# A change to a kernel

A Trainium2 kernel in Tile for eight cores. Each change is traced through the code before it is run; then its result is given, and at the end why.

## The inputs

From the reference program:

~~~python
D_MODEL = 1024
BATCH = 1
SEQ = 1024
DEPTH = 1
HEAD_DIM = 64
N_ATTN_HEADS = 16
D_ATTN = N_ATTN_HEADS * HEAD_DIM
N_RWKV_HEADS = D_MODEL // HEAD_DIM
D_RWKV = N_RWKV_HEADS * HEAD_DIM
ROPE_DIM = HEAD_DIM // 4
ROPE_THETA = 500000.0
DILATED_GROUPS = ((128, 1), (512, 4), (2048, 16))
BLOCK = 128
DECAY_LORA = 64
ICLR_LORA = 64
GATE_LORA = 128
D_FF = -(-8 * D_MODEL // (3 * 256)) * 256
RMS_EPS = 1e-6
GN_EPS = 64e-5
N_BRANCHES = 2
D_SHIFTED = 3 * D_RWKV + DECAY_LORA + ICLR_LORA + GATE_LORA
D_IN_PROJ = 3 * D_ATTN + D_SHIFTED + N_BRANCHES * D_MODEL
kernel_name = "hybrid_dilated_attn_rwkv7_block"
_drawn_inputs = setup_float32
def setup_float32(seed: int = 0) -> dict:
    key = jax.random.key(0)
    ks = jax.random.split(key, 22)
    f32 = jnp.float32
    L = DEPTH
    def nrm(k, shape, scale):
        return jax.random.normal(k, shape, f32) * scale
    return {
        "x": nrm(ks[0], (BATCH, SEQ, D_MODEL), 1.0),
        "norm_mix_g": 1.0 + nrm(ks[1], (L, D_MODEL), 0.02),
        "w_in": nrm(ks[2], (L, D_MODEL, D_IN_PROJ), D_MODEL ** -0.5),
        "shift_mu": jax.random.uniform(ks[3], (L, D_SHIFTED), f32),
        "decay_w0": jax.random.uniform(ks[4], (L, D_RWKV), f32, -6.0, 1.0),
        "decay_w2": nrm(ks[5], (L, DECAY_LORA, D_RWKV), 0.1 * DECAY_LORA ** -0.5),
        "iclr_a0": nrm(ks[6], (L, D_RWKV), 0.1),
        "iclr_a2": nrm(ks[7], (L, ICLR_LORA, D_RWKV), 0.1 * ICLR_LORA ** -0.5),
        "gate_g2": nrm(ks[8], (L, GATE_LORA, D_RWKV), GATE_LORA ** -0.5),
        "k_k": 0.85 + nrm(ks[9], (L, D_RWKV), 0.02),
        "k_a": 1.0 + nrm(ks[10], (L, D_RWKV), 0.02),
        "r_k": nrm(ks[11], (L, N_RWKV_HEADS, HEAD_DIM), 0.1),
        "ln_x_w": 1.0 + nrm(ks[12], (L, D_RWKV), 0.02),
        "ln_x_b": nrm(ks[13], (L, D_RWKV), 0.02),
        "proj_attn": nrm(ks[14], (L, D_ATTN, D_MODEL), D_ATTN ** -0.5),
        "proj_rwkv": nrm(ks[15], (L, D_RWKV, D_MODEL), D_RWKV ** -0.5),
        "w_out": nrm(ks[16], (L, D_MODEL, D_MODEL), D_MODEL ** -0.5),
        "norm_ffn_g": 1.0 + nrm(ks[17], (L, D_MODEL), 0.02),
        "ffn_w_gate": nrm(ks[18], (L, D_MODEL, D_FF), D_MODEL ** -0.5),
        "ffn_w_up": nrm(ks[19], (L, D_MODEL, D_FF), D_MODEL ** -0.5),
        "ffn_w_down": nrm(ks[20], (L, D_FF, D_MODEL), D_FF ** -0.5),
        "norm_final_g": 1.0 + nrm(ks[21], (D_MODEL,), 0.02),
    }
def setup_float32(seed=0):
    import zlib
    import numpy as np
    out = dict(_drawn_inputs(seed))
    spreads = {}
    factors = {'norm_mix_g': 4.18,
     'decay_w2': 64.0,
     'iclr_a0': 4.132,
     'iclr_a2': 4.331,
     'k_k': 200.0,
     'k_a': 8.0,
     'ln_x_w': 200.0,
     'ln_x_b': 200.0,
     'norm_ffn_g': 31.512,
     'norm_final_g': 20.729}
    for name, (base, spread) in spreads.items():
        noise = np.random.default_rng([zlib.crc32(name.encode()), seed]).standard_normal(out[name].shape)
        drawn = base * np.exp(spread * noise) if base else spread * noise
        out[name] = __import__('jax').numpy.asarray(drawn.astype(out[name].dtype))
    for name, factor in factors.items():
        out[name] = (out[name] * factor).astype(out[name].dtype)
    return out
def setup_inputs():
    return {k: jnp.asarray(v).astype(jnp.bfloat16) for k, v in setup_float32(0).items()}
~~~

## The kernel

This version passes the check below. Parts that the changes do not touch are left out, as marked.

~~~python
from collections import deque
from contextlib import ExitStack
import ml_dtypes
import numpy as np
import concourse.bass as bass
from concourse import mybir
from concourse.kernels.custom_comms.mesh import (
    tile_mesh_allgather_device,
    tile_mesh_alltoall_device,
)
F32 = mybir.dt.float32
BF = mybir.dt.bfloat16
OP = mybir.AluOpType
AF = mybir.ActivationFunctionType
AX = mybir.AxisListType
EIGHT = ("core_a", "core_b", "hbm")
GROUPS = [list(range(8))]
DECAY = float(np.exp(-0.5))
BIG = -1.0e30
T = 1024
NFF = 22
def input_shard_spec():
    row = (None, EIGHT)
    return {
        "x": (None, EIGHT, None),
        "decay_w2": (None, None, EIGHT),
        "iclr_a2": (None, None, EIGHT),
        "gate_g2": (None, None, EIGHT),
        "decay_w0": row,
        "iclr_a0": row,
        "k_k": row,
        "k_a": row,
        "ln_x_w": row,
        "ln_x_b": row,
        "r_k": (None, EIGHT, None),
    }
def _count(d):
    return (
        ((d >= 0) & (d <= 128)).astype(np.float32)
        + ((d >= 0) & (d <= 512) & (d % 4 == 0))
        + ((d >= 0) & (d % 16 == 0))
    )
# ... lines 43 to 47 left out
    stack_i = (pl[:, None] == i64[None]).astype(np.float32)
    stack_c = stack_i - 1.0 / 64
# ... lines 50 to 76 left out
    col = np.arange(T)
# ... lines 78 to 83 left out
def kernel(tc, ins, outs):
    nc = tc.nc
    pe, dve, act, pool, sp = nc.tensor, nc.vector, nc.scalar, nc.gpsimd, nc.sync
# ... lines 87 to 93 left out
    cp = stack.enter_context(tc.sbuf_pool(name="cst", bufs=1))
    tp = stack.enter_context(tc.sbuf_pool(name="tmp", bufs=2))
# ... lines 96 to 100 left out
    BANKS = {"r0": 2, "r1": 2, "f": 2, "a": 2}
    def order_after(later, earlier):
        tc.add_manual_dep(
            later.ins,
            earlier.ins.name,
            mybir.DependencyInfo(mybir.DependencyClass.NoSync, mybir.DependencyReason.DATA),
            reason="activation table order",
        )
    HF = range(2)
    sw = [prep.tile([128, 512], F32, name=f"sw{i}") for i in HF]
    S = [prep.tile([128, 512], F32, name=f"S{i}") for i in HF]
    hm = [prep.tile([128, 4, 128], BF, name=f"hm{i}") for i in HF]
    def bank(tag, name):
        return pp.tile([128, 512], F32, name=name, tag=tag, bufs=BANKS[tag])
    def cv(ap):
        return ap.rearrange("p (c t) -> p c t", t=64)
    def tv(ap):
        return ap.rearrange("p (a b) -> p a b", b=128)
    def flat(ap):
        return ap.rearrange("p a b -> p (a b)")
    def bc(ap, shape):
        return ap.to_broadcast(shape)
    x_own = cp.tile([128, T], BF, name="x_own")
    sp.dma_start(out=x_own[:], in_=ins["x"][0])
    rowsA = cp.tile([8, 128], BF, name="rowsA")
    sp.dma_start(out=rowsA[:], in_=ins["norm_mix_g"][0].rearrange("(a b) -> a b", b=128))
    cs = cp.tile([128, csmall.shape[1]], BF, name="cs")
    sp.dma_start(out=cs[:], in_=csmall_d[:, :])
    w_in = ins["w_in"][0].rearrange("(k p) c -> p k c", p=128)
    wl = prep.tile([128, 8, 256], BF, name="wl", tag="w4")
    sp.dma_start(out=wl[:], in_=w_in[:, :, 6144:6400])
    def gate(dst, src):
        dve.tensor_copy(dst, src)
    def load_cols(name, off, n=128, after=None):
        w = prep.tile([128, 8, n], BF, name=name, tag=f"w{n // 64}", bufs=(4 if n == 128 else 1))
        if after is not None:
            gate(w[0:1, 0, 0:1], after)
        sp.dma_start(out=w[:], in_=w_in[:, :, bass.ds(pid * n + off, n)])
        return w
    rows = cp.tile([32, 128], BF, name="rows")
# ... lines 141 to 144 left out
    )
    def row(q, i, n, ap):
        q.dma_start(out=rows[i : i + n, :], in_=ap)
    row(act, 19, 2, ins["shift_mu"][0, 3072:3328].rearrange("(a b) -> a b", b=128))
# ... lines 149 to 158 left out
    w2p = cp.tile([128, 128], BF, name="w2p")
    a2p = cp.tile([128, 128], BF, name="a2p")
    g2 = cp.tile([128, 128], BF, name="g2")
    dve.memset(w2p[64:128, :], 0.0)
    dve.memset(a2p[0:64, :], 0.0)
    sp.dma_start(out=w2p[0:64, :], in_=ins["decay_w2"][0])
    sp.dma_start(out=a2p[64:128, :], in_=ins["iclr_a2"][0])
    sp.dma_start(out=g2[:], in_=ins["gate_g2"][0])
    off = 0
    def take(n):
        nonlocal off
        v = cs[:, off : off + n]
        off += n
        return v
    ident = take(128)
    stack_i, stack_c, m_strict, m_incl, m1t = (take(64) for _ in range(5))
# ... lines 175 to 178 left out
    mhalf = cp.tile([128, 1], F32, name="mhalf")
    pool.memset(mhalf[:], -0.5)
    last_square, last_pow = [], []
    def rstd_of(halves, name):
        ss = []
        for i, src in enumerate(halves):
            junk = tp.tile([128, T // len(halves)], BF, name=f"{name}_j{i}", tag="junk", bufs=1)
            s_ = cp.tile([128, 1], F32, name=f"{name}_ss{i}")
            last_square[:] = [act.activation(junk[:], src, AF.Square, accum_out=s_[:])]
            ss.append(s_)
        ms = cp.tile([128, 1], F32, name=name + "_ms")
        dve.tensor_scalar(ms[:], ss[0][:], 1.0 / T, 1e-6, OP.mult, OP.add)
        for s_ in ss[1:]:
            m2 = cp.tile([128, 1], F32, name=name + "_ms2")
            dve.scalar_tensor_tensor(m2[:], s_[:], 1.0 / T, ms[:], OP.mult, OP.add)
            ms = m2
        rs = cp.tile([128, 1], F32, name=name + "_rs")
        last_pow[:] = [pool.tensor_tensor(rs[:], ms[:], mhalf[:, 0:1], OP.pow)]
        return rs
    def norm_T(halves, rs, gcols, dst, name):
        for hf in range(2):
            h = tp.tile([128, 512], BF, name=f"{name}_h{hf}", tag="t1", bufs=4)
            dve.tensor_scalar(h[:], halves[hf], rs[:, 0:1], None, OP.mult)
            ps = bank(f"r{hf}", f"{name}_p{hf}")
            for k in range(4):
                pe.matmul(
                    ps[:, 128 * k : 128 * k + 128], lhsT=h[:, 128 * k : 128 * k + 128], rhs=ident, start=True, stop=True
                )
            dve.tensor_tensor(dst[hf], tv(ps[:]), bc(gcols(hf).unsqueeze(2), [128, 4, 128]), OP.mult)
# ... lines 208 to 212 left out
    gmix = cp.tile([128, 8], F32, name="gmix")
    dve.tensor_copy(gmix[:], vga[:, 0:8])
    hT = [prep.tile([128, 8, 4, 128], BF, name=f"hT{i}") for i in range(2)]
    def two(p, name, shape=(128, 512), dt=BF, tag=None, bufs=None):
        kw = {} if tag is None else {"tag": tag, "bufs": bufs}
        return [p.tile(list(shape), dt, name=f"{name}{hf}", **kw) for hf in HF]
    zeroed = []
    def new_bd(name, eng):
        ts = two(core, name, (128, 8, 128))
        for t_ in ts:
            for ap in (t_[0:64, :, 64:128], t_[64:128, :, 0:64]):
                z = eng.memset(ap, 0.0)
                if eng is pool:
                    zeroed.append(z)
        return ts
    def c3(name, p=core):
        return two(p, name, (128, 8, 64))
    vps = bank("f", "vps")
    pe.matmul(vps[:, 0:32], lhsT=rows[:], rhs=ident[0:32, 0:32], start=True, stop=True)
    vec = cp.tile([128, 32], F32, name="vec")
    dve.tensor_copy(vec[:], vps[:, 0:32])
    omu = cp.tile([128, 5], F32, name="omu")
    dve.tensor_scalar(omu[:], vec[:, 16:21], -1.0, 1.0, OP.mult, OP.add)
    nkk = cp.tile([128, 2], F32, name="nkk")
    dve.tensor_scalar(nkk[:, 0:1], vec[:, 23:24], -1.0, None, OP.mult)
    dve.tensor_scalar(nkk[:, 1:2], vec[:, 24:25], -1.0, 1.0, OP.mult, OP.add)
    cbias = cp.tile([128, 2], F32, name="cbias")
    dve.memset(cbias[:, 0:1], 20.0 * float(np.log(2.0)))
    dve.memset(cbias[:, 1:2], 64e-5)
    def col(i):
        return vec[:, i : i + 1]
    norm_T(xh, rs1, lambda hf: gmix[:, 4 * hf : 4 * hf + 4], [t[:] for t in hm], "n1")
    bdb, bda, bdA, bdT0 = (new_bd(n, dve) for n in ("bdb", "bda", "bdA", "bdT0"))
    bdk, bdv, bdAk, bdP, bdVc = (new_bd(n, pool) for n in ("bdk", "bdv", "bdAk", "bdP", "bdVc"))
    smask = core.tile([128, 512], BF, name="smask")
    zeroed.append(pool.memset(smask[:], 1.0))
    pool.memset(cv(smask[:])[:, :, 0:1], 0.0)
    k_s, r_s, v_s = two(prep, "k_s"), two(core, "r_s"), two(core, "v_s")
    a_s, g_s = two(prep, "a_s"), two(core, "g_s")
    Pi, Pib, un, kkp, kka, km = (two(prep, n) for n in ("Pi", "Pib", "un", "kkp", "kka", "km"))
    P = two(core, "P", (128, 8, 66))
    rt, at, dpc, bv = c3("rt"), c3("at"), c3("dpc"), two(core, "bv")
    for hf in HF:
        pool.memset(P[hf][:, :, 0:1], 1.0)
    ms_ = {n: tp.tile([128, T + 2], BF, name="m" + n, tag="m" + n, bufs=1) for n in "kr"}
# ... lines 258 to 260 left out
    QA = [core.tile([128, T], BF, name=f"QA{h}") for h in range(2)]
    KA = [core.tile([128, T], BF, name=f"KA{h}") for h in range(2)]
    VA = core.tile([128, 8, 2, 66], BF, name="VA")
    ones = cp.tile([128, 128], BF, name="ones")
# ... lines 265 to 269 left out
    gtr = cp.tile([128, 8, 256], BF, name="gtr")
    obr = cp.tile([128, 8, 128], BF, name="obr")
    oar = cp.tile([128, 8, 128], BF, name="oar")
# ... lines 273 to 286 left out
    lora = prep.tile([128, 8, 258], BF, name="lora")
    lm = cp.tile([128, 258], BF, name="lm")
    lmu = cp.tile([128, 2, 130], BF, name="lmu")
# ... lines 290 to 312 left out
    for z in zeroed:
        tc.add_manual_dep(
# ... lines 315 to 318 left out
        )
    def proj_part(ps, w, c0, hf, ks):
        for k in ks:
            pe.matmul(
                tv(ps[:]),
                lhsT=w[:, k, c0 : c0 + 128],
                rhs=hT[k // 4][:, 4 * hf : 4 * hf + 4, k % 4, :],
                start=(k == 0),
                stop=(k == 7),
            )
    def mix(m, ps, j, dst, hf):
        o = 512 * hf
        act.activation(m[:, o + 1 : o + 513], ps[:], AF.Identity, scale=col(16 + j))
        dve.scalar_tensor_tensor(dst[:], ps[:], omu[:, j : j + 1], m[:, o : o + 512], OP.mult, OP.add)
    def lin(w, rhs, tag, name):
        ps = bank(tag, name)
        pe.matmul(tv(ps[:]), lhsT=w, rhs=rhs, start=True, stop=True)
        return ps
    def bd_parts(t_):
        return t_[0:64, :, 0:64], t_[64:128, :, 64:128]
    def bd_copy(dst, src3, e0, e1):
        d0, d1 = bd_parts(dst)
        e0(d0, src3[0:64])
        e1(d1, src3[64:128])
    vcp, acp, pcp = dve.tensor_copy, act.copy, pool.tensor_copy
    def c8(lhs, rhs, ps, start=True):
        v = cv(ps[:])
        for c in range(8):
            pe.matmul(v[:, c, :], lhsT=lhs[:, c, :], rhs=rhs(c), start=start, stop=(start or c == 7))
    def of(t_):
        return lambda c: t_[:, c, :]
    def mask8(m):
        return bc(m.unsqueeze(1), [128, 8, 64])
    att, sec, pend = deque(), deque(), []
    def flush():
        while pend:
            pend.pop(0)()
    def fill(t, qs=None):
        for q in qs or (sec, att):
            while t > 0 and q:
                cost, mm, ev = q.popleft()
                mm()
                flush()
                if ev:
                    pend.append(ev)
                t -= cost
    def unit_proj(w, c0, hf, name, ev):
        box = []
        def mm(ks):
            def go():
                if not box:
                    box.append(bank("a", name))
                proj_part(box[0], w(), c0, hf, ks)
            return go
        for q in range(4):
            att.append((0.53, mm(range(2 * q, 2 * q + 2)), (lambda: ev(box[0])) if q == 3 else None))
    wbox = {}
    def unit_rope(n, hf, dst):
        s_ = slice(512 * hf, 512 * hf + 512)
        qc = tp.tile([128, 512], BF, name=f"{n}c{hf}", tag="qc", bufs=2)
        qs = tp.tile([128, 512], BF, name=f"{n}s{hf}", tag="qs", bufs=2)
        def ev(ps):
            qb = tp.tile([128, 512], BF, name=f"{n}b{hf}", tag="qb")
            act.copy(qb[:], ps[:])
            dve.tensor_tensor(qc[:], qb[:], cosf[:, s_], OP.mult)
            dve.tensor_tensor(qs[:], qb[:], sinf[:, s_], OP.mult)
        unit_proj(lambda: wbox[n], 0, hf, f"p{n}{hf}", ev)
        box = []
        def rot_mm():
            box.append(bank("a", f"p{n}2{hf}"))
            pe.matmul(box[0][:], lhsT=ident, rhs=qc[:], start=True, stop=False)
            pe.matmul(box[0][:], lhsT=rot, rhs=qs[:], start=False, stop=True)
        def rot_ev():
            act.copy(dst[0][0:64, s_], box[0][0:64, :])
            act.copy(dst[1][0:64, s_], box[0][64:128, :])
        return (0.53, rot_mm, rot_ev)
    def unit_va(hf):
        box = []
        def mm(b):
            def go():
                if not box:
                    box.append(bank("a", f"vap{hf}"))
                for k in range(8):
                    pe.matmul(
                        box[0][:, 128 * b : 128 * b + 128],
                        lhsT=hT[k // 4][:, 4 * hf + b, k % 4, :],
                        rhs=wbox["va"][:, k, :],
                        start=(k == 0),
                        stop=(k == 7),
                    )
            return go
        def ev():
            act.copy(VA[:, 4 * hf : 4 * hf + 4, :, 0:64], box[0][:].rearrange("p (b h d) -> p b h d", b=4, h=2))
        for b in range(4):
            att.append((0.53, mm(b), ev if b == 3 else None))
    gts = prep.tile([128, 8, 2, 128], BF, name="gts")
    rots = []
    for n, dst in (("q", QA), ("k", KA)):
        for hf in HF:
# ... lines 418 to 424 left out
        for hf in HF:
# ... lines 426 to 432 left out
    def send_gates():
        flush()
        tile_mesh_alltoall_device(tc, gtr[:], gts[:].rearrange("p s b t -> p s (b t)"), replica_groups=GROUPS)
    att.append((0.0, send_gates, None))
    lazy = {}
    def stream(p, ap, shape, name):
        w = p.tile(shape, BF, name=name, tag="wstream")
        sp.dma_start(out=w[:], in_=ap)
        return w
    def kview(name):
        return ins[name][0].rearrange("(k p) c -> p k c", p=128)
    def open_released():
        nonlocal right
        right.close()
        right = ExitStack()
        pr2 = right.enter_context(tc.sbuf_pool(name="pr2", bufs=1, side="right", reuse_waits="tile"))
        wR = right.enter_context(tc.sbuf_pool(name="wR", bufs=5, side="right", reuse_waits="tile"))
        lazy["wR"] = wR
        for n in ("proj_rwkv", "proj_attn"):
# ... lines 452 to 455 left out
        lazy["gfin"] = pr2.tile([128, T], BF, name="gfin")
        sp.dma_start(out=lazy["gfin"][:], in_=ins["norm_final_g"][:].unsqueeze(0).to_broadcast([128, T]))
        for h in range(2):
            lazy[f"PT{h}"] = pr2.tile([128, 36, 128], BF, name=f"PT{h}")
        lazy["oTok"] = pr2.tile([128, 8, 128], BF, name="oTok")
        lazy["oaT"] = pr2.tile([128, 8, 128], BF, name="oaT")
    att.append((0.0, open_released, None))
    def unit_max(h, b, D, mx, mx2):
        n = 128 * (b + 1)
        for s0 in range(0, n, 512):
            s1 = min(n, s0 + 512)
            box = []
            def mm(s0=s0, s1=s1, box=box):
                box.append(bank("a", "psc"))
                pe.matmul(
                    box[0][:, 0 : s1 - s0],
                    lhsT=QA[h][0:64, 128 * b : 128 * b + 128],
                    rhs=KA[h][0:64, s0:s1],
                    start=True,
                    stop=True,
                )
            def ev(s0=s0, s1=s1, box=box):
                junk = tp.tile([128, 512], BF, name="mjunk", tag="mjunk", bufs=1)
                dve.tensor_tensor_reduce(
                    junk[:, 0 : s1 - s0],
                    box[0][:, 0 : s1 - s0],
                    mbias[:, T - n + s0 : T - n + s1],
                    1.0,
                    -3.0e38,
                    OP.add,
                    OP.max,
                    mx[:, b : b + 1] if s0 == 0 else mx2[:, b - 4 : b - 3],
                )
                if s1 == n:
                    if b >= 4:
                        dve.tensor_tensor(mx[:, b : b + 1], mx[:, b : b + 1], mx2[:, b - 4 : b - 3], OP.max)
                    dve.tensor_scalar(D[:, b, :], ident, mx[:, b : b + 1], -1.0, OP.mult, OP.mult)
            att.append(((s1 - s0) / 1950.0, mm, ev))
    def unit_negmax(h, hf, D):
        box = []
        def mm():
            box.append(bank("a", "pmr"))
            pe.matmul(box[0][:], lhsT=ones[:], rhs=flat(D[:, 4 * hf : 4 * hf + 4, :]), start=True, stop=True)
        att.append((0.26, mm, lambda: act.copy(QA[h][64:65, 512 * hf : 512 * hf + 512], box[0][64:65, :])))
    base = [sum(8 - j for j in range(kb)) for kb in range(8)]
    def unit_exp(h, kb):
        n = T - 128 * kb
        for s0 in range(0, n, 512):
            s1 = min(n, s0 + 512)
            box = []
            def mm(s0=s0, s1=s1, box=box):
                box.append(bank("a", "psT"))
                pe.matmul(
                    box[0][:, 0 : s1 - s0],
                    lhsT=KA[h][:, 128 * kb : 128 * kb + 128],
                    rhs=QA[h][:, 128 * kb + s0 : 128 * kb + s1],
                    start=True,
                    stop=True,
                )
            def ev(s0=s0, s1=s1, box=box):
                dst = flat(lazy[f"PT{h}"][:, base[kb] + s0 // 128 : base[kb] + s1 // 128, :])
                act.activation(dst, box[0][:, 0 : s1 - s0], AF.Exp, scale=0.125)
                dve.tensor_tensor(dst, dst, mcnt[:, s0:s1], OP.mult)
            att.append(((s1 - s0) / 1950.0, mm, ev))
    def unit_pv(h, hf):
        box = []
        def mm(bb):
            def go():
                if not box:
                    box.append(bank("a", "po"))
                b = 4 * hf + bb
                for kb in range(b + 1):
                    pe.matmul(
                        box[0][:, 65 * bb : 65 * bb + 65],
                        lhsT=lazy[f"PT{h}"][:, base[kb] + b - kb, :],
                        rhs=VA[:, kb, h, 0:65],
                        start=(kb == 0),
                        stop=(kb == b),
                    )
            return go
        def ev():
            pv = box[0][:, 0:260].rearrange("p (b d) -> p b d", d=65)
            rec = tp.tile([128, 4, 1], F32, name="rec", tag="rec")
            dve.reciprocal(rec[:], pv[:, :, 64:65])
            dve.tensor_tensor(
                lazy["oTok"][:, 4 * hf : 4 * hf + 4, 64 * h : 64 * h + 64],
                pv[:, :, 0:64],
                bc(rec[:], [128, 4, 64]),
                OP.mult,
            )
        for bb in range(4):
            att.append((0.035 * (4 * hf + bb + 1), mm(bb), ev if bb == 3 else None))
    def unit_oT(hf):
        box = []
        def mm():
            box.append(bank("a", "ot"))
            for b in range(4):
                pe.matmul(
                    box[0][:, 128 * b : 128 * b + 128],
                    lhsT=lazy["oTok"][:, 4 * hf + b, :],
                    rhs=ident,
                    start=True,
                    stop=True,
                )
        att.append((0.26, mm, lambda: lazy.update(last=act.copy(lazy["oaT"][:, 4 * hf : 4 * hf + 4, :], tv(box[0][:])))))
    Ds = []
    for h in range(2):
        D = tp.tile([128, 8, 128], BF, name=f"D{h}", tag="D", bufs=2)
        mx = cp.tile([128, 8], F32, name=f"mx{h}")
        mx2 = cp.tile([128, 4], F32, name=f"mx2{h}")
        Ds.append(D)
        for b in range(8):
            unit_max(h, b, D, mx, mx2)
        if h == 0:
            for hf in HF:
                unit_negmax(0, hf, D)
    for kb in range(8):
        unit_exp(0, kb)
    for hf in HF:
        unit_negmax(1, hf, Ds[1])
    for kb in range(4):
        unit_exp(1, kb)
    for hf in HF:
        unit_pv(0, hf)
    for kb in range(4, 8):
        unit_exp(1, kb)
    for hf in HF:
        unit_pv(1, hf)
    for hf in HF:
        unit_oT(hf)
# ... lines 586 to 589 left out
    pr = [bank("a", f"pr{hf}") for hf in HF]
    early, rest = range(0, 4), range(4, 8)
    for w, pss in ((wk, pk), (wr, pr)):
        for hf in HF:
            proj_part(pss[hf], w, 0, hf, early)
    for hf in HF:
        proj_part(pk[hf], wk, 0, hf, rest)
    after = hT[0][0:1, 0, 0, 0:1]
    wv = load_cols("wv", 5120, after=after)
    wbox["q"] = load_cols("wq", 0, after=after)
    cb = prep.tile([128, 2, T], BF, name="cb")
    gate(cb[0:1, 0, 0:1], after)
    sp.dma_start(out=cb[:], in_=cbig_d[:, 0 : 2 * T].rearrange("p (a b) -> p a b", b=T))
# ... lines 603 to 613 left out
    cm = core.tile([128, 2, T], BF, name="cm")
    gate(cm[0:1, 0, 0:1], lora[0:1, 0, 0:1])
    sp.dma_start(out=cm[:], in_=cbig_d[:, 2 * T : 4 * T].rearrange("p (a b) -> p a b", b=T))
    mbias, mcnt = cm[:, 0, :], cm[:, 1, :]
    def lo(hf, b, ps_=slice(0, 128)):
        return lora[ps_, 4 * hf : 4 * hf + 4, 128 * b : 128 * b + 128]
    for hf in HF:
        act.activation(lo(hf, 0, slice(0, 64)), lo(hf, 0, slice(0, 64)), AF.Tanh)
    for hf in HF:
# ... lines 623 to 625 left out
    for hf in HF:
# ... lines 627 to 633 left out
    for hf in HF:
# ... lines 635 to 638 left out
    pv = [bank(f"r{hf}", f"pv{hf}") for hf in HF]
    proj_part(pv[0], wv, 0, 0, range(4))
    nps = [lin(headones, tv(sq[hf][:]), "f", f"nps{hf}") for hf in HF]
    for hf in HF:
# ... lines 643 to 647 left out
    for hf in HF:
        dve.tensor_scalar(un[hf][:], k_s[hf][:], nkk[:, 0:1], None, OP.mult)
    for hf in HF:
# ... lines 651 to 654 left out
    for hf in HF:
        act.activation(ms_["r"][:, 512 * hf + 1 : 512 * hf + 513], pr[hf][:], AF.Identity, scale=col(16))
        for q, d in enumerate(bd_parts(bdb[hf])):
            hs = slice(64 * q, 64 * q + 64)
            dve.tensor_tensor(d, cv(kka[hf][:])[hs], cv(Pib[hf][:])[hs], OP.mult)
    for hf in HF:
        dve.scalar_tensor_tensor(
            r_s[hf][:], pr[hf][:], omu[:, 0:1], ms_["r"][:, 512 * hf : 512 * hf + 512], OP.mult, OP.add
        )
        act.activation(ms_["v"][:, 512 * hf + 1 : 512 * hf + 513], pv[hf][:], AF.Identity, scale=col(18))
    bdT = [bdT0, bda]
    At = c3("At")
    Tt = two(core, "Tt", (128, 8, 64), tag="Tt", bufs=4)
    Tn = two(core, "Tn", (128, 8, 64), tag="Tn", bufs=4)
    X = two(core, "X", (128, 8, 128))
    Vc, Bh, Rb, Rk = c3("Vc"), c3("Bh"), c3("Rb"), c3("Rk")
    bdB, bdK = bdv, bdb
    pAt = []
    for hf in HF:
        pAt.append(bank(f"r{hf}", f"pAt{hf}"))
        c8(bdb[hf], of(at[hf]), pAt[hf])
    for hf in HF:
        dve.tensor_tensor(At[hf][:], cv(pAt[hf][:]), mask8(m_strict), OP.mult)
        bd_copy(bdA[hf], At[hf][:], acp, pcp)
        dve.tensor_tensor(Tt[hf][:], At[hf][:], mask8(m1t), OP.mult)
        dve.tensor_tensor(Tt[hf][:], Tt[hf][:], mask8(stack_i), OP.add)
        bd_copy(bdT[0][hf], Tt[hf][:], vcp, vcp)
    for hf in HF:
        act.activation(Pi[hf][:], S[hf][:], AF.Exp, scale=DECAY)
        pool.tensor_tensor(dpc[hf][:], mask8(stack_i), bc(P[hf][:, :, 64:65], [128, 8, 64]), OP.mult)
        dve.tensor_scalar(km[hf][:], a_s[hf][:], col(24), nkk[:, 1:2], OP.mult, OP.add)
        dve.tensor_tensor(km[hf][:], km[hf][:], k_s[hf][:], OP.mult)
    for hf in HF:
        dve.scalar_tensor_tensor(
            v_s[hf][:], pv[hf][:], omu[:, 2:3], ms_["v"][:, 512 * hf : 512 * hf + 512], OP.mult, OP.add
        )
        bd_copy(bdv[hf], cv(v_s[hf][:]), acp, pcp)
        dve.tensor_tensor(rt[hf][:], cv(r_s[hf][:]), P[hf][:, :, 1:65], OP.mult)
        d0, d1 = bd_parts(bdk[hf])
        dve.tensor_tensor(d0, cv(km[hf][:])[0:64], cv(Pi[hf][:])[0:64], OP.mult)
        pool.tensor_tensor(d1, cv(km[hf][:])[64:128], cv(Pi[hf][:])[64:128], OP.mult)
    def simple(tag_name, mmf, evf, cost=0.27):
        box = []
        def mm():
            box.append(bank("f", tag_name))
            mmf(box[0])
        sec.append((cost, mm, lambda: evf(box[0])))
    def ev_ak(hf):
        def ev(ps):
            for q, d in enumerate(bd_parts(bdAk[hf])):
                hs = slice(64 * q, 64 * q + 64)
                dve.tensor_tensor(d, cv(ps[:])[hs], bc(m_strict[hs].unsqueeze(1), [64, 8, 64]), OP.mult)
        return ev
    def secondary(hf):
        def ev_vc(ps):
            act.copy(Vc[hf][:], cv(ps[:]))
            bd_copy(bdVc[hf], Vc[hf][:], pcp, pcp)
        def ev_bh(ps):
            act.copy(Bh[hf][:], cv(ps[:]))
            bd_copy(bdB[hf], Bh[hf][:], pcp, pcp)
        simple("pXa", lambda ps: c8(bda[hf], lambda c: stack_i, ps), lambda ps: act.copy(X[hf][:, :, 0:64], cv(ps[:])))
        simple("pVc", lambda ps: c8(bdv[hf], lambda c: stack_c, ps), ev_vc)
        simple("pAk", lambda ps: c8(bdk[hf], of(at[hf]), ps), ev_ak(hf))
        simple("pBh", lambda ps: c8(bdb[hf], of(dpc[hf]), ps), ev_bh)
        simple(
            "pRb",
            lambda ps: c8(bdb[hf], of(rt[hf]), ps),
            lambda ps: dve.tensor_tensor(Rb[hf][:], cv(ps[:]), mask8(m_incl), OP.mult),
        )
    def secondary2(hf):
        simple("pXv", lambda ps: c8(bdAk[hf], of(Vc[hf]), ps), lambda ps: act.copy(X[hf][:, :, 64:128], cv(ps[:])))
        simple("pKh", lambda ps: c8(bdk[hf], of(dpc[hf]), ps), lambda ps: bd_copy(bdK[hf], cv(ps[:]), acp, acp))
        simple(
            "pRk",
            lambda ps: c8(bdk[hf], of(rt[hf]), ps),
            lambda ps: dve.tensor_tensor(Rk[hf][:], cv(ps[:]), mask8(m_incl), OP.mult),
        )
    def secondary3(hf):
        pb = tp.tile([128, 512], BF, name=f"pb{hf}", tag="t1", bufs=4)
        def pre():
            dve.scalar_tensor_tensor(pb[:], r_s[hf][:], col(27), km[hf][:], OP.mult, OP.mult)
        def mm(ps):
            pe.matmul(ps[:], lhsT=headones, rhs=pb[:], start=True, stop=True)
        sec.insert(len(sec) - 4, (0.0, pre, None))
        simple("bps", mm, lambda ps: dve.tensor_tensor(bv[hf][:], ps[:], v_s[hf][:], OP.mult))
        simple(
            "pg",
            lambda ps: pe.matmul(tv(ps[:]), lhsT=g2[:], rhs=lo(hf, 1), start=True, stop=True),
            lambda ps: act.copy(g_s[hf][:], ps[:]),
        )
    for hf in HF:
        secondary(hf)
    for hf in HF:
        secondary2(hf)
    for hf in HF:
        secondary3(hf)
    fill(2.1, (att,))
    for hf in HF:
        ps = bank(f"r{hf}", f"pTn{hf}")
        c8(bdT[0][hf], lambda c: stack_i, ps)
        act.copy(Tn[hf][:], cv(ps[:]))
        fill(0.5)
    todo = []
    for L in range(5):
        Q, n2, t2, pq = [], [], [], []
        for hf in HF:
            pq.append(bank(f"r{hf}", "pQ"))
            c8(bdA[hf], of(Tn[hf]), pq[hf])
        for hf in HF:
            q_ = core.tile([128, 8, 64], BF, name=f"Q{L}{hf}", tag="Q", bufs=2)
            dve.tensor_tensor(q_[:], cv(pq[hf][:]), mask8(lev[L]), OP.mult)
            bd_copy(bdP[hf], q_[:], vcp, vcp)
            Q.append(q_)
            if todo:
                todo.pop(0)()
        fill(0.6)
        for hf in HF:
            old = bdT[L % 2][hf]
            if L < 4:
                ps = bank(f"r{hf}", "pTn2")
                pe.matmul(ps[:], lhsT=ident, rhs=flat(Tn[hf][:]), start=True, stop=False)
                c8(old, of(Q[hf]), ps, start=False)
                n_ = core.tile([128, 8, 64], BF, name=f"Tn{L + 1}{hf}", tag="Tn", bufs=4)
# ... lines 778 to 782 left out
            t_ = core.tile([128, 8, 64], BF, name=f"Tt{L + 1}{hf}", tag="Tt", bufs=4)
# ... lines 784 to 792 left out
        Tt = t2
    fill(10.0, (sec,))
    flush()
    bdTf = bdT[1]
    bdW, bdU, bdM, bdS = bdT[0], bdA, bdP, bdk
    U, Nn, Qt, Sall = c3("U"), c3("Nn"), c3("Qt"), c3("Sall")
    obT = core.tile([128, 8, 128], BF, name="obT")
    for hf in HF:
        ps = bank(f"r{hf}", "pW")
        c8(bdTf[hf], lambda c: X[hf][:, c, 0:64], ps)
        bd_copy(bdW[hf], cv(ps[:]), vcp, acp)
        ps = bank(f"r{hf}", "pU")
# ... lines 805 to 808 left out
    for hf in HF:
        ps = bank(f"r{hf}", "pMt")
        pe.matmul(ps[:], lhsT=ident, rhs=flat(dpc[hf][:]), start=True, stop=False)
        c8(bdW[hf], of(Bh[hf]), ps, start=False)
        bd_copy(bdM[hf], cv(ps[:]), acp, vcp)
        ps = bank(f"r{hf}", "pNn")
# ... lines 815 to 819 left out
    for hf in HF:
        ps = bank("f", "pQt")
        pe.matmul(ps[:], lhsT=ident, rhs=flat(rt[hf][:]), start=True, stop=False)
        c8(bdW[hf], of(Rb[hf]), ps, start=False)
        act.copy(Qt[hf][:], cv(ps[:]))
    yps = []
    def y_start(hf):
        yps.append(bank("f", f"yp{hf}"))
        yv = cv(yps[hf][:])
        for c in range(8):
            pe.matmul(yv[:, c, :], lhsT=bdU[hf][:, c, :], rhs=Rb[hf][:, c, :], start=(c == 0), stop=False)
            pe.matmul(yv[:, c, :], lhsT=bdVc[hf][:, c, :], rhs=Rk[hf][:, c, :], start=False, stop=False)
    def y_end(hf):
        yv = cv(yps[hf][:])
        for c in range(8):
            if hf or c:
                pe.matmul(yv[:, c, :], lhsT=bdS[hf][:, c, :], rhs=Qt[hf][:, c, :], start=False, stop=(c == 7))
    rvs, yqs = [], []
    def gn_a(hf):
        yq = tp.tile([128, 512], BF, name=f"yq{hf}", tag="t1", bufs=4)
        act.activation(yq[:], yps[hf][:], AF.Square)
        yqs.append(yq)
    def gn_b(hf):
        rv = tp.tile([128, 512], F32, name=f"rv{hf}", tag="rv")
        ps = bank(f"r{hf}", "vp")
        pe.matmul(ps[:], lhsT=headones, rhs=yqs[hf][:], start=True, stop=True)
        act.activation(rv[:], ps[:], AF.Ln, scale=1.0 / 64, bias=cbias[:, 1:2])
        act.activation(rv[:], rv[:], AF.Exp, scale=-0.5)
        dve.tensor_tensor(rv[:], yps[hf][:], rv[:], OP.mult)
        dve.scalar_tensor_tensor(rv[:], rv[:], col(25), bv[hf][:], OP.mult, OP.add)
        dve.scalar_tensor_tensor(
            flat(obT[:, 4 * hf : 4 * hf + 4, :]), rv[:], col(26), g_s[hf][:], OP.add, OP.mult
        )
# ... lines 853 to 855 left out
    for c in range(2, 16):
        h0, c0 = divmod(c - 1, 8)
# ... lines 858 to 867 left out
        elif c == 7:
            bd_copy(bdS[0], Sall[0][:], pcp, pcp)
            fill(0.3)
        elif c == 12:
            y_end(0)
            gn_a(0)
        elif c == 15:
            gn_b(0)
        else:
            fill(0.3)
    bd_copy(bdS[1], Sall[1][:], vcp, vcp)
    fill(0.5)
    y_end(1)
    gn_a(1)
    fill(0.8)
    gn_b(1)
    tile_mesh_alltoall_device(tc, obr[:], obT[:], replica_groups=GROUPS)
    fill(1000.0)
    flush()
    tile_mesh_alltoall_device(tc, oar[:], lazy["oaT"][:], replica_groups=GROUPS)
    manual.__exit__(None, None, None)
    w_pr, w_pa, w_wo, wR, gfin, last = (
# ... lines 890 to 892 left out
    left = ExitStack()
    wL = left.enter_context(tc.sbuf_pool(name="wL", bufs=6, reuse_waits="tile"))
    bp = left.enter_context(tc.sbuf_pool(name="phb", bufs=1, reuse_waits="tile"))
    w_wo.append(stream(wL, kview("w_out")[:, :, 512:1024], [128, 8, 512], "w_out1"))
    gt = flat(gtr[:])
    silu_set = act.preload_act_table_set("silu_and_others")
    order_after(silu_set, last)
# ... lines 900 to 902 left out
    def proj_T(w, rhs, tag, name):
        ps = bank(tag, name)
        for fb in range(4):
            for k in range(8):
                pe.matmul(
                    ps[:, 128 * fb : 128 * fb + 128],
                    lhsT=w[:, k, 128 * fb : 128 * fb + 128],
                    rhs=rhs[:, k, :],
                    start=(k == 0),
                    stop=(k == 7),
                )
        return ps
    mT = [bp.tile([128, 4, 128], BF, name=f"mT{i}") for i in range(2)]
    mb = [bp.tile([128, 512], F32, name=f"mb{i}") for i in range(2)]
    ma = [bp.tile([128, 512], F32, name=f"ma{i}") for i in range(2)]
    for hf in HF:
# ... lines 919 to 921 left out
    for hf in HF:
# ... lines 923 to 926 left out
    x2 = [bp.tile([128, 512], F32, name=f"x2{i}") for i in range(2)]
    for hf in HF:
        ps = bank("f", "pwo")
# ... lines 930 to 934 left out
    h2 = [bp.tile([128, 4, 128], BF, name=f"h2{i}") for i in range(2)]
    norm_T(x2h, rs2, lambda hf: vec[:, 8 + 4 * hf : 12 + 4 * hf], [t[:] for t in h2], "n2")
    ffT = bp.tile([128, NFF, 128], BF, name="ffT")
    vg, vu = kview("ffn_w_gate"), kview("ffn_w_up")
    for j in range(6):
        n = min(512, 2816 - 512 * j)
        cols = slice(512 * j, 512 * j + n)
        cg = stream(wL, vg[:, :, cols], [128, 8, n], f"fg{j}")
        cu = stream(wL, vu[:, :, cols], [128, 8, n], f"fu{j}")
        pg_, pu_ = bank(f"r{j % 2}", "pfg"), bank("a", "pfu")
        for w, ps in ((cg, pg_), (cu, pu_)):
            for fb in range(n // 128):
                for k in range(8):
# ... lines 948 to 954 left out
        sg = tp.tile([128, 512], BF, name="sg", tag="t1", bufs=4)
# ... lines 956 to 958 left out
    x3 = [bp.tile([128, 512], F32, name=f"x3{i}") for i in range(2)]
    for hf in HF:
# ... lines 961 to 970 left out
    fin = bp.tile([128, T], BF, name="fin")
    for hf in HF:
        s = slice(512 * hf, 512 * hf + 512)
        dve.scalar_tensor_tensor(fin[:, s], x3h[hf], rs3[:, 0:1], gfin[:, s], OP.mult, OP.mult)
    allo = bp.tile([128, 8, T], BF, name="allo")
    tile_mesh_allgather_device(tc, allo[:], fin[:], "R p f -> S p R f", replica_groups=GROUPS)
    sp.dma_start(out=out[0].rearrange("(r p) d -> p r d", p=128), in_=allo[:])
# ... lines 978 to 981 left out
~~~

## The check

Each version is built for the chip and then run in the instruction-level simulator with its race detector on. The run must end, and the outputs must be finite and agree with the reference within bounds. A version can fail by a data race, a semaphore race, a deadlock, NaN or inf, wrong values, a read of memory that it has not written, or a refusal by the build. The simulator fills memory that was never written with NaN and refuses most reads of bytes that still belong to an earlier tile. Tile gives a tile its slot at its first write; tiles of one tag take their slots in the order in which the code first writes them, while other ready work may be reordered; a deadlock over slots is found when the kernel is built.

## Change 1, to the kernel above

~~~diff
--- before.py
+++ after.py
@@ -19,6 +19,7 @@
 BIG = -1.0e30
 T = 1024
 NFF = 22
+FILL_T = 1.0
 def input_shard_spec():
     row = (None, EIGHT)
     return {
@@ -349,25 +350,29 @@
         return lambda c: t_[:, c, :]
     def mask8(m):
         return bc(m.unsqueeze(1), [128, 8, 64])
-    att, sec, pend = deque(), deque(), []
-    def flush():
-        while pend:
-            pend.pop(0)()
+    att, sec, pend = deque(), deque(), deque()
+    spread = {"tags": ("a",), "n": 0, "depth": 1}
+    def atag():
+        spread["n"] += 1
+        return spread["tags"][spread["n"] % len(spread["tags"])]
+    def flush(keep=0):
+        while len(pend) > keep:
+            pend.popleft()()
     def fill(t, qs=None):
         for q in qs or (sec, att):
             while t > 0 and q:
                 cost, mm, ev = q.popleft()
                 mm()
-                flush()
+                flush(spread["depth"] - 1)
                 if ev:
                     pend.append(ev)
                 t -= cost
-    def unit_proj(w, c0, hf, name, ev):
+    def unit_proj(w, c0, hf, name, ev, tag="a"):
         box = []
         def mm(ks):
             def go():
                 if not box:
-                    box.append(bank("a", name))
+                    box.append(bank(tag, name))
                 proj_part(box[0], w(), c0, hf, ks)
             return go
         for q in range(4):
@@ -382,9 +387,10 @@
             act.copy(qb[:], ps[:])
             dve.tensor_tensor(qc[:], qb[:], cosf[:, s_], OP.mult)
             dve.tensor_tensor(qs[:], qb[:], sinf[:, s_], OP.mult)
-        unit_proj(lambda: wbox[n], 0, hf, f"p{n}{hf}", ev)
+        unit_proj(lambda: wbox[n], 0, hf, f"p{n}{hf}", ev, "f" if n == "q" else "a")
         box = []
         def rot_mm():
+            flush()
             box.append(bank("a", f"p{n}2{hf}"))
             pe.matmul(box[0][:], lhsT=ident, rhs=qc[:], start=True, stop=False)
             pe.matmul(box[0][:], lhsT=rot, rhs=qs[:], start=False, stop=True)
@@ -466,7 +472,7 @@
             s1 = min(n, s0 + 512)
             box = []
             def mm(s0=s0, s1=s1, box=box):
-                box.append(bank("a", "psc"))
+                box.append(bank(atag(), "psc"))
                 pe.matmul(
                     box[0][:, 0 : s1 - s0],
                     lhsT=QA[h][0:64, 128 * b : 128 * b + 128],
@@ -494,7 +500,8 @@
     def unit_negmax(h, hf, D):
         box = []
         def mm():
-            box.append(bank("a", "pmr"))
+            flush()
+            box.append(bank(atag(), "pmr"))
             pe.matmul(box[0][:], lhsT=ones[:], rhs=flat(D[:, 4 * hf : 4 * hf + 4, :]), start=True, stop=True)
         att.append((0.26, mm, lambda: act.copy(QA[h][64:65, 512 * hf : 512 * hf + 512], box[0][64:65, :])))
     base = [sum(8 - j for j in range(kb)) for kb in range(8)]
@@ -504,7 +511,9 @@
             s1 = min(n, s0 + 512)
             box = []
             def mm(s0=s0, s1=s1, box=box):
-                box.append(bank("a", "psT"))
+                if kb == 0:
+                    flush()
+                box.append(bank(atag(), "psT"))
                 pe.matmul(
                     box[0][:, 0 : s1 - s0],
                     lhsT=KA[h][:, 128 * kb : 128 * kb + 128],
@@ -515,14 +524,15 @@
             def ev(s0=s0, s1=s1, box=box):
                 dst = flat(lazy[f"PT{h}"][:, base[kb] + s0 // 128 : base[kb] + s1 // 128, :])
                 act.activation(dst, box[0][:, 0 : s1 - s0], AF.Exp, scale=0.125)
-                dve.tensor_tensor(dst, dst, mcnt[:, s0:s1], OP.mult)
+                (pool if kb % 3 == 1 else dve).tensor_tensor(dst, dst, mcnt[:, s0:s1], OP.mult)
             att.append(((s1 - s0) / 1950.0, mm, ev))
     def unit_pv(h, hf):
         box = []
         def mm(bb):
             def go():
                 if not box:
-                    box.append(bank("a", "po"))
+                    flush()
+                    box.append(bank(atag(), "po"))
                 b = 4 * hf + bb
                 for kb in range(b + 1):
                     pe.matmul(
@@ -548,7 +558,8 @@
     def unit_oT(hf):
         box = []
         def mm():
-            box.append(bank("a", "ot"))
+            flush()
+            box.append(bank(atag(), "ot"))
             for b in range(4):
                 pe.matmul(
                     box[0][:, 128 * b : 128 * b + 128],
@@ -558,27 +569,34 @@
                     stop=True,
                 )
         att.append((0.26, mm, lambda: lazy.update(last=act.copy(lazy["oaT"][:, 4 * hf : 4 * hf + 4, :], tv(box[0][:])))))
-    Ds = []
-    for h in range(2):
-        D = tp.tile([128, 8, 128], BF, name=f"D{h}", tag="D", bufs=2)
-        mx = cp.tile([128, 8], F32, name=f"mx{h}")
-        mx2 = cp.tile([128, 4], F32, name=f"mx2{h}")
-        Ds.append(D)
-        for b in range(8):
-            unit_max(h, b, D, mx, mx2)
-        if h == 0:
-            for hf in HF:
-                unit_negmax(0, hf, D)
-    for kb in range(8):
-        unit_exp(0, kb)
+    Ds = [tp.tile([128, 8, 128], BF, name=f"D{h}", tag="D", bufs=2) for h in range(2)]
+    mxs = [(cp.tile([128, 8], F32, name=f"mx{h}"), cp.tile([128, 4], F32, name=f"mx2{h}")) for h in range(2)]
+    for b in range(8):
+        unit_max(0, b, Ds[0], *mxs[0])
+    for hf in HF:
+        unit_negmax(0, hf, Ds[0])
+    def alternate(first, second):
+        nonlocal att
+        whole, parts = att, []
+        for f in (first, second):
+            att = deque()
+            f()
+            parts.append(att)
+        att = whole
+        while parts[0] or parts[1]:
+            for p_ in parts:
+                if p_:
+                    att.append(p_.popleft())
+    alternate(
+        lambda: [unit_exp(0, kb) for kb in range(8)],
+        lambda: [unit_max(1, b, Ds[1], *mxs[1]) for b in range(8)],
+    )
     for hf in HF:
         unit_negmax(1, hf, Ds[1])
-    for kb in range(4):
-        unit_exp(1, kb)
-    for hf in HF:
-        unit_pv(0, hf)
-    for kb in range(4, 8):
-        unit_exp(1, kb)
+    alternate(
+        lambda: [unit_exp(1, kb) for kb in range(8)],
+        lambda: [unit_pv(0, hf) for hf in HF],
+    )
     for hf in HF:
         unit_pv(1, hf)
     for hf in HF:
@@ -657,11 +675,6 @@
         for q, d in enumerate(bd_parts(bdb[hf])):
             hs = slice(64 * q, 64 * q + 64)
             dve.tensor_tensor(d, cv(kka[hf][:])[hs], cv(Pib[hf][:])[hs], OP.mult)
-    for hf in HF:
-        dve.scalar_tensor_tensor(
-            r_s[hf][:], pr[hf][:], omu[:, 0:1], ms_["r"][:, 512 * hf : 512 * hf + 512], OP.mult, OP.add
-        )
-        act.activation(ms_["v"][:, 512 * hf + 1 : 512 * hf + 513], pv[hf][:], AF.Identity, scale=col(18))
     bdT = [bdT0, bda]
     At = c3("At")
     Tt = two(core, "Tt", (128, 8, 64), tag="Tt", bufs=4)
@@ -673,26 +686,35 @@
     for hf in HF:
         pAt.append(bank(f"r{hf}", f"pAt{hf}"))
         c8(bdb[hf], of(at[hf]), pAt[hf])
+    fill(1.6, (att,))
     for hf in HF:
         dve.tensor_tensor(At[hf][:], cv(pAt[hf][:]), mask8(m_strict), OP.mult)
         bd_copy(bdA[hf], At[hf][:], acp, pcp)
         dve.tensor_tensor(Tt[hf][:], At[hf][:], mask8(m1t), OP.mult)
         dve.tensor_tensor(Tt[hf][:], Tt[hf][:], mask8(stack_i), OP.add)
         bd_copy(bdT[0][hf], Tt[hf][:], vcp, vcp)
-    for hf in HF:
+        ps = bank(f"r{hf}", f"pTn{hf}")
+        c8(bdT[0][hf], lambda c: stack_i, ps)
+        act.copy(Tn[hf][:], cv(ps[:]))
+        dve.scalar_tensor_tensor(
+            r_s[hf][:], pr[hf][:], omu[:, 0:1], ms_["r"][:, 512 * hf : 512 * hf + 512], OP.mult, OP.add
+        )
+        fill(1.0, (att,))
+    for hf in HF:
+        pool.tensor_tensor(dpc[hf][:], mask8(stack_i), bc(P[hf][:, :, 64:65], [128, 8, 64]), OP.mult)
+    def inputs(hf):
         act.activation(Pi[hf][:], S[hf][:], AF.Exp, scale=DECAY)
-        pool.tensor_tensor(dpc[hf][:], mask8(stack_i), bc(P[hf][:, :, 64:65], [128, 8, 64]), OP.mult)
+        act.activation(ms_["v"][:, 512 * hf + 1 : 512 * hf + 513], pv[hf][:], AF.Identity, scale=col(18))
         dve.tensor_scalar(km[hf][:], a_s[hf][:], col(24), nkk[:, 1:2], OP.mult, OP.add)
         dve.tensor_tensor(km[hf][:], km[hf][:], k_s[hf][:], OP.mult)
-    for hf in HF:
+        d0, d1 = bd_parts(bdk[hf])
+        pool.tensor_tensor(d1, cv(km[hf][:])[64:128], cv(Pi[hf][:])[64:128], OP.mult)
+        dve.tensor_tensor(d0, cv(km[hf][:])[0:64], cv(Pi[hf][:])[0:64], OP.mult)
         dve.scalar_tensor_tensor(
             v_s[hf][:], pv[hf][:], omu[:, 2:3], ms_["v"][:, 512 * hf : 512 * hf + 512], OP.mult, OP.add
         )
-        bd_copy(bdv[hf], cv(v_s[hf][:]), acp, pcp)
+        bd_copy(bdv[hf], cv(v_s[hf][:]), pcp, pcp)
         dve.tensor_tensor(rt[hf][:], cv(r_s[hf][:]), P[hf][:, :, 1:65], OP.mult)
-        d0, d1 = bd_parts(bdk[hf])
-        dve.tensor_tensor(d0, cv(km[hf][:])[0:64], cv(Pi[hf][:])[0:64], OP.mult)
-        pool.tensor_tensor(d1, cv(km[hf][:])[64:128], cv(Pi[hf][:])[64:128], OP.mult)
     def simple(tag_name, mmf, evf, cost=0.27):
         box = []
         def mm():
@@ -712,18 +734,26 @@
         def ev_bh(ps):
             act.copy(Bh[hf][:], cv(ps[:]))
             bd_copy(bdB[hf], Bh[hf][:], pcp, pcp)
+        return ev_vc, ev_bh
+    def u_xa(hf):
         simple("pXa", lambda ps: c8(bda[hf], lambda c: stack_i, ps), lambda ps: act.copy(X[hf][:, :, 0:64], cv(ps[:])))
-        simple("pVc", lambda ps: c8(bdv[hf], lambda c: stack_c, ps), ev_vc)
+    def u_vc(hf):
+        simple("pVc", lambda ps: c8(bdv[hf], lambda c: stack_c, ps), secondary(hf)[0])
+    def u_ak(hf):
         simple("pAk", lambda ps: c8(bdk[hf], of(at[hf]), ps), ev_ak(hf))
-        simple("pBh", lambda ps: c8(bdb[hf], of(dpc[hf]), ps), ev_bh)
+    def u_bh(hf):
+        simple("pBh", lambda ps: c8(bdb[hf], of(dpc[hf]), ps), secondary(hf)[1])
+    def u_rb(hf):
         simple(
             "pRb",
             lambda ps: c8(bdb[hf], of(rt[hf]), ps),
             lambda ps: dve.tensor_tensor(Rb[hf][:], cv(ps[:]), mask8(m_incl), OP.mult),
         )
-    def secondary2(hf):
+    def u_xv(hf):
         simple("pXv", lambda ps: c8(bdAk[hf], of(Vc[hf]), ps), lambda ps: act.copy(X[hf][:, :, 64:128], cv(ps[:])))
-        simple("pKh", lambda ps: c8(bdk[hf], of(dpc[hf]), ps), lambda ps: bd_copy(bdK[hf], cv(ps[:]), acp, acp))
+    def u_kh(hf):
+        simple("pKh", lambda ps: c8(bdk[hf], of(dpc[hf]), ps), lambda ps: bd_copy(bdK[hf], cv(ps[:]), acp, vcp))
+    def u_rk(hf):
         simple(
             "pRk",
             lambda ps: c8(bdk[hf], of(rt[hf]), ps),
@@ -735,25 +765,25 @@
             dve.scalar_tensor_tensor(pb[:], r_s[hf][:], col(27), km[hf][:], OP.mult, OP.mult)
         def mm(ps):
             pe.matmul(ps[:], lhsT=headones, rhs=pb[:], start=True, stop=True)
-        sec.insert(len(sec) - 4, (0.0, pre, None))
+        late.append((0.0, pre, None))
         simple("bps", mm, lambda ps: dve.tensor_tensor(bv[hf][:], ps[:], v_s[hf][:], OP.mult))
         simple(
             "pg",
             lambda ps: pe.matmul(tv(ps[:]), lhsT=g2[:], rhs=lo(hf, 1), start=True, stop=True),
             lambda ps: act.copy(g_s[hf][:], ps[:]),
         )
-    for hf in HF:
-        secondary(hf)
-    for hf in HF:
-        secondary2(hf)
+    late = []
     for hf in HF:
         secondary3(hf)
-    fill(2.1, (att,))
-    for hf in HF:
-        ps = bank(f"r{hf}", f"pTn{hf}")
-        c8(bdT[0][hf], lambda c: stack_i, ps)
-        act.copy(Tn[hf][:], cv(ps[:]))
-        fill(0.5)
+    late += list(sec)
+    sec.clear()
+    per_level = [
+        [(u_xa, 0), (u_xa, 1)],
+        [(u_vc, 0), (u_ak, 0), (u_rb, 0)],
+        [(u_bh, 0), (u_vc, 1), (u_ak, 1)],
+        [(u_xv, 0), (u_xv, 1), (u_rb, 1), (u_bh, 1)],
+        [(u_kh, 0), (u_kh, 1), (u_rk, 0), (u_rk, 1)],
+    ]
     todo = []
     for L in range(5):
         Q, n2, t2, pq = [], [], [], []
@@ -767,7 +797,12 @@
             Q.append(q_)
             if todo:
                 todo.pop(0)()
-        fill(0.6)
+        if L < 2:
+            inputs(L)
+        for f, hf in per_level[L]:
+            f(hf)
+        fill(1.2, (sec,))
+        fill(FILL_T, (att,))
         for hf in HF:
             old = bdT[L % 2][hf]
             if L < 4:
@@ -793,6 +828,7 @@
         Tt = t2
     fill(10.0, (sec,))
     flush()
+    sec.extend(late)
     bdTf = bdT[1]
     bdW, bdU, bdM, bdS = bdT[0], bdA, bdP, bdk
     U, Nn, Qt, Sall = c3("U"), c3("Nn"), c3("Qt"), c3("Sall")
@@ -871,17 +907,17 @@
         elif c == 12:
             y_end(0)
             gn_a(0)
-        elif c == 15:
-            gn_b(0)
         else:
             fill(0.3)
     bd_copy(bdS[1], Sall[1][:], vcp, vcp)
-    fill(0.5)
+    gn_b(0)
+    fill(0.3)
     y_end(1)
     gn_a(1)
-    fill(0.8)
+    fill(0.5)
     gn_b(1)
     tile_mesh_alltoall_device(tc, obr[:], obT[:], replica_groups=GROUPS)
+    spread.update(tags=("a", "r0", "r1", "f"), depth=4)
     fill(1000.0)
     flush()
     tile_mesh_alltoall_device(tc, oar[:], lazy["oaT"][:], replica_groups=GROUPS)
@@ -893,7 +929,12 @@
     left = ExitStack()
     wL = left.enter_context(tc.sbuf_pool(name="wL", bufs=6, reuse_waits="tile"))
     bp = left.enter_context(tc.sbuf_pool(name="phb", bufs=1, reuse_waits="tile"))
-    w_wo.append(stream(wL, kview("w_out")[:, :, 512:1024], [128, 8, 512], "w_out1"))
+    def stream_late(ap, shape, name):
+        w = wL.tile(shape, BF, name=name, tag="wstream")
+        gate(w[0:1, 0, 0:1], oar[0:1, 0, 0:1])
+        sp.dma_start(out=w[:], in_=ap)
+        return w
+    w_wo.append(stream_late(kview("w_out")[:, :, 512:1024], [128, 8, 512], "w_out1"))
     gt = flat(gtr[:])
     silu_set = act.preload_act_table_set("silu_and_others")
     order_after(silu_set, last)
@@ -939,8 +980,9 @@
     for j in range(6):
         n = min(512, 2816 - 512 * j)
         cols = slice(512 * j, 512 * j + n)
-        cg = stream(wL, vg[:, :, cols], [128, 8, n], f"fg{j}")
-        cu = stream(wL, vu[:, :, cols], [128, 8, n], f"fu{j}")
+        load = stream_late if j < 3 else lambda *a_: stream(wL, *a_)
+        cg = load(vg[:, :, cols], [128, 8, n], f"fg{j}")
+        cu = load(vu[:, :, cols], [128, 8, n], f"fu{j}")
         pg_, pu_ = bank(f"r{j % 2}", "pfg"), bank("a", "pfu")
         for w, ps in ((cg, pg_), (cu, pu_)):
             for fb in range(n // 128):
~~~

### Trace

1. Hunks in order.
 - `FILL_T` is added.
 - `pend` becomes a deque, `flush(keep)` gains a depth, and `atag()` picks a PSUM tag.
 - `unit_proj` takes a tag, with "q" going to `f`.
 - `rot_mm`, negmax, exp at kb 0, pv and oT call `flush()` first.
 - The exp mask moves to `pool` for kb 1, 4, 7.
 - `alternate` interleaves the attention units.
 - `r_s`, `Tn` and `dpc` move. `inputs(hf)` runs at L = 0 and 1. `per_level` spreads the secondaries and `late` postpones bps/pg.
 - `gn_b(0)` moves after the c loop, and the tail uses four tags at depth 4.
 - `stream_late` gates w_out1 and fg/fu 0 to 2 on `oar`.

2. Does depth 1 keep the old meaning? `flush(spread["depth"] - 1)` is `flush(0)`, so each evacuation is still emitted right after the next mm. Equivalent.

3. The first att fill now precedes the reads of `pr`, which hold both `a` slots. `fill(1.6, (att,))` leaves 1.07, 0.54, 0.01 and then goes negative: four parts. If the queue starts with q hf 0, that is its whole projection, in `f`, whose `nps` tiles come earlier in the code. At hf 0, `r_s[0]` reads `pr[0]` before `fill(1.0, ...)` runs two parts (0.47, -0.06). At hf 1, `r_s[1]` reads `pr[1]` before two more, which finish q hf 1. An `a` tile asked for by a rotation therefore follows the reads that free a slot. The exact order of rotations lies in left-out lines 418 to 432.

4. Tag `r0`: `pv[0]` and `pAt[0]` fill two slots, and `pv[0]` now lives until `v_s` in `inputs(0)`. `pTn0` needs a slot. `dve.tensor_tensor(At[hf]...)` is the last reader of `pAt0` and is emitted before. That slot returns to the free pool, then serves pTn0, pQ0 and so on, one at a time. For `r1` the same holds until `inputs(1)` at L = 1. `pTn2` needs pQ's slot, freed by the `q_` multiply, which does not depend on pTn2. No cycle, though there is less overlap.

5. Are the operands of the moved work written first? `inputs(0)` at L = 0 writes bdk, bdv and rt for half 0, and these are read by pVc, pAk and pRb at L = 1. `inputs(1)` precedes pVc/pAk of half 1 at L = 2 and its pRb at L = 3. For `ms_["v"]`, half 0 writes columns 1..512 and reads 0..511; half 1 writes 513..1024 and reads 512..1023. Column 512 comes from half 0, emitted earlier. Column 0 is set in a part left out, as before.

6. Aliases: `bdB, bdK = bdv, bdb`, and `bdT[1]` is `bda`.
 - pXa reads bda at L = 0, before that level's second hf loop, so before the new T can be copied there.
 - pBh evacuates into bdv at L = 2 (half 0) and L = 3 (half 1); the pVc reads are at L = 1 and L = 2.
 - pKh evacuates into bdb at L = 4; pAt, pBh and pRb have all read it by L = 3.
 - A level has at most four units, costing 1.08 against 1.2, so none slips.
 - The last evacuation of a level is emitted by the first mm of `fill(FILL_T, (att,))`. In particular bdAk of half 1 (L = 2) is written before pXv at L = 3.

7. Engine rules: the new `pcp, pcp` for bdv reads `v_s`, which is SBUF. pKh's `acp, vcp` read PSUM with ScalarE and VectorE. The Pool multiply in exp touches only PT and mcnt. The Trainium skill's PSUM page bars GpSimd from PSUM, and none of these crosses that rule.

8. `late` holds pre0, pre1, bps0, pg0, bps1, pg1. The `pre` closures read `km`, a prep tile, and pg reads `lora`, also prep. Could `open_released` come first? Before `sec.extend(late)` the printed att fills run about 18 parts of 0.53, while q, k and va projections with rotations alone are 28. After that, `fill` takes `sec` before `att`. So `pre` and pg precede the release.

9. Can bps/pg starve on `f` because `yps` holds it? If both y_start calls preceded bps, bps would need an `f` slot, the slot gn_b's read of `yps`, and gn_b's matmul would stand behind bps on TensorE: a cycle. The printed fills after `sec.extend` are inside the c loop. One `fill(0.3)` runs pre0, pre1, bps0, pg0; the next runs bps1, pg1. With only yp0 open, pg0 waits for bps0's VectorE read, which does not depend on pg0, so it clears. The y_start calls and any fills at lines 805 to 819 and 853 to 867 are left out; this stays open.

10. `gn_b(0)` after the loop: y_end(0) and gn_a(0) are at c = 12, and bv/g_s are emitted by the early fills. Its r0 bank is free by then apart from short-lived chain tiles.

11. `alternate`: `nonlocal att` swaps the deque, the units append to the swapped one, and `att = whole` restores it. Exp of head 0 and max of head 1 give 12 units each (two for long spans, one for short).
 - The first exp calls `flush()`, so the row 64 copies of QA are emitted before it.
 - pv's first part flushes every exp of head 0 before reading PT0. pv of head 1 flushes all exps of head 1.
 - negmax flushes D, and oT flushes oTok.

12. Depth 4 and four tags: before mm(k), evacuations k-4 to k-1 may be pending. A tag recurs every four takes with two slots, so mm(k) needs k-8 released, already emitted. The long-lived `po` at index k shares its tag with k+4, in the second slot. Part 4 flushes, so po is evacuated before k+8. If the interleave runs at depth 1 on `a` alone, each exp is evacuated after the following pv part, which takes no bank except at its own flush. No cycle.

13. After `fill(1000.0)` and `flush()`, `lazy["last"]` exists.

14. `stream_late`: `oar` is filled by the exchange traced before it, and the gate writes one bf16 in partition 0 of `w` before the DMA overwrites it. Six wL slots take w_out1, fg0, fu0, fg1, fu1, fg2. fu2 waits for w_out1, whose matmuls are emitted ahead of the FFN loop. DVE stalls until oar lands, but the exchange was issued without needing that gate.

15. Weighing: no printed line gives a stale or missing operand. The riskiest new access is pKh's evacuation into bdb while half 1 still needs bdb; the `per_level` list closes it by putting `(u_rb, 1), (u_bh, 1)` at L = 3 and pKh at L = 4. The residual doubt is a slot deadlock on `f` around y_start and the late units, decided by unprinted lines. A pass is forecast.

Verdict before the run: it passes the check (chance of passing: 73 in 100).

### Result

The version passed the check.

## Why change 1 passed

A near version deadlocked:

~~~text
concourse.bass_interp.DeadlockException: Deadlock detected!
Tile pq20_591 (needed by I-592, InstMatmult from kernel.py::394) is waiting for a slot of tag 'a' of pool 'ps' (bufs=2); all of that tag's slots are held by pr0_370, pr1_371.
If the tiles on a line above must be live at the same time, raise bufs= for their tag or give some of them another tag.
Core 0, ins I-593, InstMatmult from kernel.py::395 deadlocked waiting for instruction I-592, InstMatmult from kernel.py::394 to start in instruction I-593
Core 0, ins I-599, InstMatmult from kernel.py::323 deadlocked waiting for instruction I-593, InstMatmult from kernel.py::395 to start in instruction I-599
[cut]
~~~

From that version to this one (the hunks that bear on the fault; 6 others are left out):

~~~diff
--- before.py
+++ after.py
@@ -691,5 +697,8 @@
         c8(bdT[0][hf], lambda c: stack_i, ps)
         act.copy(Tn[hf][:], cv(ps[:]))
-        fill(1.1, (att,))
+        dve.scalar_tensor_tensor(
+            r_s[hf][:], pr[hf][:], omu[:, 0:1], ms_["r"][:, 512 * hf : 512 * hf + 512], OP.mult, OP.add
+        )
+        fill(1.0, (att,))
     for hf in HF:
         pool.tensor_tensor(dpc[hf][:], mask8(stack_i), bc(P[hf][:, :, 64:65], [128, 8, 64]), OP.mult)
@@ -698,7 +707,4 @@
         act.activation(ms_["v"][:, 512 * hf + 1 : 512 * hf + 513], pv[hf][:], AF.Identity, scale=col(18))
         dve.tensor_scalar(km[hf][:], a_s[hf][:], col(24), nkk[:, 1:2], OP.mult, OP.add)
-        dve.scalar_tensor_tensor(
-            r_s[hf][:], pr[hf][:], omu[:, 0:1], ms_["r"][:, 512 * hf : 512 * hf + 512], OP.mult, OP.add
-        )
         dve.tensor_tensor(km[hf][:], km[hf][:], k_s[hf][:], OP.mult)
         d0, d1 = bd_parts(bdk[hf])
~~~

The riskiest place is tag `a`, which has two slots ("a": 2). `pr = [bank("a", f"pr{hf}") for hf in HF]` takes both, and only the activation into `ms_["r"]` and the `r_s` multiply-add read them. A rotation needs a third tile from that tag.

In this version `r_s[hf]` is issued on VectorE before `fill(1.0, (att,))`. The earlier `fill(1.6, (att,))` runs four parts: the whole of q's first half, which uses `f`, if the queue starts with it (its order is in left-out lines). So `pr[0]` gets its last read before the first rotation can be issued.

The near version kept `r_s` in `inputs(hf)`, after the fills, and its `fill(1.1, (att,))` ran three parts per half against two here, which brings the rotation earlier. Its message says pq20, the rotation of q's first half, waits while pr0 and pr1 hold all slots of `a`. I-593 and I-599 stand behind I-592. Likely rest of the cycle (the message is cut): the `pQ` matmuls queue on TensorE behind I-592, VectorE's `q_` multiply waits for them, and `r_s` follows that multiply on VectorE.

The rule, from the code and the message: where the order on the engines is fixed, as under `tc.manual_schedule` here, a queue must not wait for a slot whose releasing read comes later, behind work of that same queue. The original kernel issued both `r_s` before any printed fill of `att`. The build and simulator pass; nothing was run on a chip.

The trace in hindsight. Step 3 decided it: the `pr` reads precede the rotation's request for `a`. Its counts of four, two and two parts recompute correctly, as do step 8's 18 and 28 and step 11's 12 units.

Step 12 is false in "Part 4 flushes": `flush()` is called only under `if not box`, so only on the first part, and the flush in `fill` at depth 4 keeps three evacuations. Its conclusion stands: the next `po`, or at the latest the flush after take k+7, emits that evacuation before take k+8.

The pass settles step 9's open doubt about `f` for this build. Steps 3 and 9 rested partly on left-out lines. Step 3's opening is too wide: the activations into `ms_["r"]` read `pr` before the first fill, and only the `r_s` reads follow it. Step 9 is wrong that the printed fills after `sec.extend` are inside the c loop: `fill(0.3)`, `fill(0.5)` and `fill(1000.0)` also follow the loop.

To carry over. When filler work is moved ahead of the last reader of PSUM tiles and the order on the engines is fixed, count the slots of the tag that the filler asks for, and check that the releasing read does not depend, also through the order on its own engine, on the waiting matmul or on work queued behind it.
